# A change to a kernel

A Trainium2 kernel in raw Bass. Each change is traced through the code before it is run; then its result is given, and at the end why.

## The inputs

From the reference program:

~~~python
D_MODEL = 1024
BATCH = 1
SEQ = 256
DEPTH = 2
POOL_WIDTH = D_MODEL // 2
N_POOL_GROUPS = 4
POOL_GROUP_DIM = POOL_WIDTH // N_POOL_GROUPS
POOL_WINDOWS = (2, 4, 8, 16)
HGRN_WIDTH = D_MODEL // 2
HGRN_EXPAND = 128
HGRN_HEADS = HGRN_WIDTH // HGRN_EXPAND
HGRN_HK = HGRN_HEADS * HGRN_EXPAND
HGRN_HEAD_V = HGRN_WIDTH // HGRN_HEADS
CHUNK = 64
N_BRANCHES = 2
OFF_Q = POOL_WIDTH
OFF_F = OFF_Q + HGRN_HK
OFF_I = OFF_F + HGRN_HK
OFF_G = OFF_I + HGRN_WIDTH
OFF_GATES = OFF_G + HGRN_WIDTH
IN_COLS = OFF_GATES + N_BRANCHES * D_MODEL
D_FF_DENSE = 2816
N_EXPERTS = 8
TOP_K = 2
D_FF_EXPERT = 3584
N_DENSE = (DEPTH + 1) // 2
N_MOE = DEPTH // 2
EPS = 1e-6
LB_FLOOR = 1e-30
kernel_name = "hybrid_pool_hgrn2_gated_moe_trunk"
_drawn_inputs = setup_inputs
def setup_inputs(seed: int = 0) -> dict:
    key = jax.random.key(seed)
    ks = jax.random.split(key, 24)
    f32 = jnp.float32
    def w(k, shape, fan_in):
        return jax.random.normal(k, shape, f32) * (fan_in ** -0.5)
    def gain(k, shape):
        return 1.0 + 0.05 * jax.random.normal(k, shape, f32)
    return {
        "x": jax.random.normal(ks[0], (BATCH, SEQ, D_MODEL), f32),
        "attn_norm_w": gain(ks[1], (DEPTH, D_MODEL)),
        "w_in": w(ks[2], (DEPTH, D_MODEL, IN_COLS), D_MODEL),
        "gate_bias": 0.01 * jax.random.normal(ks[3], (DEPTH, N_BRANCHES * D_MODEL), f32),
        "pool_w": w(ks[4], (DEPTH, N_POOL_GROUPS, POOL_GROUP_DIM, POOL_GROUP_DIM), POOL_GROUP_DIM),
        "pool_scale": gain(ks[5], (DEPTH, POOL_WIDTH)),
        "pool_up": w(ks[6], (DEPTH, POOL_WIDTH, D_MODEL), POOL_WIDTH),
        "hgrn_lower_bounds": 0.5 * jax.random.normal(ks[7], (DEPTH, HGRN_HK), f32),
        "hgrn_norm_w": gain(ks[8], (DEPTH, HGRN_HEAD_V)),
        "hgrn_up": w(ks[9], (DEPTH, HGRN_WIDTH, D_MODEL), HGRN_WIDTH),
        "w_out": w(ks[10], (DEPTH, D_MODEL, D_MODEL), D_MODEL),
        "ffn_norm_w": gain(ks[11], (DEPTH, D_MODEL)),
        "dense_w_gate": w(ks[12], (N_DENSE, D_MODEL, D_FF_DENSE), D_MODEL),
        "dense_w_up": w(ks[13], (N_DENSE, D_MODEL, D_FF_DENSE), D_MODEL),
        "dense_w_down": w(ks[14], (N_DENSE, D_FF_DENSE, D_MODEL), D_FF_DENSE),
        "moe_router": w(ks[15], (N_MOE, D_MODEL, N_EXPERTS), D_MODEL),
        "moe_w_gate": w(ks[16], (N_MOE, N_EXPERTS, D_MODEL, D_FF_EXPERT), D_MODEL),
        "moe_w_up": w(ks[17], (N_MOE, N_EXPERTS, D_MODEL, D_FF_EXPERT), D_MODEL),
        "moe_w_down": w(ks[18], (N_MOE, N_EXPERTS, D_FF_EXPERT, D_MODEL), D_FF_EXPERT),
        "final_norm_w": gain(ks[19], (D_MODEL,)),
    }
def setup_inputs(seed=0):
    import zlib
    import numpy as np
    out = dict(_drawn_inputs(seed))
    spreads = {}
    factors = {'gate_bias': 4.382}
    for name, (base, spread) in spreads.items():
        noise = np.random.default_rng([zlib.crc32(name.encode()), seed]).standard_normal(out[name].shape)
        drawn = base * np.exp(spread * noise) if base else spread * noise
        out[name] = __import__('jax').numpy.asarray(drawn.astype(out[name].dtype))
    for name, factor in factors.items():
        out[name] = (out[name] * factor).astype(out[name].dtype)
    return out
~~~

## The kernel

This version passes the check below. Parts that the changes do not touch are left out, as marked.

~~~python
from contextlib import ExitStack
import concourse.bass as bass
from concourse import mybir
F32 = mybir.dt.float32
F32R = mybir.dt.float32r
I32 = mybir.dt.int32
U32 = mybir.dt.uint32
ALU = mybir.AluOpType
ACT = mybir.ActivationFunctionType
AX_X = mybir.AxisListType.X
P = 128
T = 256
TH = T // P
D = 1024
KT = D // P
DEPTH = 2
HEADS = 4
POOL_TILES = 4
WINDOWS = (2, 4, 8, 16)
PAD = 16
F_DENSE = 2816
N_EXP = 8
# ... lines 23 to 28 left out
LN_EXP = "natural_log_exp_and_others"
UNIT = 2048
SPLITS = 3
POOL_QUARTERS = 2
POOL_QUARTERS_EXP = 1
GROUP = 512
GT = GROUP // P
CAP = 96
MAX_EXTRA = (2 * T) // (CAP + 1)
ITEMS = N_EXP + MAX_EXTRA
COLS = ITEMS + 1
LEVELS = ["diag", "cross"] + [64, 32, 16, 8, 4, 2, 1]
NL = len(LEVELS)
C_ATTN, C_FFN, C_BIAS, C_PSCALE, C_LB, C_HNORM, C_ROWS = 0, 16, 32, 64, 72, 80, 82
# ... lines 43 to 48 left out
DENSE = dense_groups(F_DENSE)
# ... lines 50 to 57 left out
def plan():
    jobs, units, ahead = {}, [], {}
    a_units = [0]
    def job(*key):
        jobs[key if len(key) > 1 else key[0]] = len(jobs)
        event(*key)
    def event(*key):
        ahead[key if len(key) > 1 else key[0]] = len(units) + SPLITS
    def chunk(name, l, c, parts, keys, last="job", value=None):
        for key in keys:
            job(*key)
        for part in range(parts):
            if part < parts - 1:
                a_units[0] += 1
                units.append((name, l, c, part, "unit", a_units[0]))
            else:
                units.append((name, l, c, part, last, keys[-1] if last == "job" else value))
        for key in keys:
            ahead[key] = len(units) - 1 + SPLITS
        if last == "down":
            ahead["down", c] = len(units) - 1 + SPLITS
    job("params")
    for i in range(4):
# ... lines 81 to 94 stand in the diff
        job("norm", l, 1)
        if l == 0:
            for kind, i in swiglu_order(DENSE):
# ... lines 98 to 105 left out
                else:
                    chunk("dense_d", l, i, full, [], "down", i + 1)
# ... lines 108 to 115 stand in the diff
          hgrn_norm_w, hgrn_up, w_out, ffn_norm_w, dense_w_gate, dense_w_up, dense_w_down,
          moe_router, moe_w_gate, moe_w_up, moe_w_down, final_norm_w, out):
    JOB, UNITS, AHEAD, A_LOOP = plan()
    U_LOOP = len(UNITS)
    UNIT_OF = {u[:4]: n for n, u in enumerate(UNITS)}
# ... lines 121 to 126 left out
    for kind, i, part in MOE:
# ... lines 128 to 144 left out
    with ExitStack() as ctx:
        def sb(name, shape, dt=F32):
            return ctx.enter_context(nc.sbuf_tensor(name, shape, dt))
        def sem(name):
            return ctx.enter_context(nc.semaphore(name))
# ... lines 150 to 152 left out
        xT = sb("xT", [P, KT, T])
# ... lines 154 to 158 left out
        gates_mem = sb("gates_mem", [P, 16 * T])
        G = sb("G", [P, HEADS, T])
        og_mem = sb("og_mem", [P, HEADS * T])
        v_tok = sb("v_tok", [P, TH, HEADS * P])
        e_mem = sb("e_mem", [P, 2, HEADS * T])
        score_mem = sb("score_mem", [P, 3 * 512])
        th_mem = sb("th_mem", [P, 4 * T])
        masks = sb("masks", [P, NL - 2, P])
        ident = sb("ident", [P, P])
# ... lines 168 to 170 left out
        before = sb("before", [P, P])
        scan_keep = sb("scan_keep", [P, T])
        rows = sb("rows", [C_ROWS, P])
        cols = sb("cols", [P, C_ROWS])
        half_bias = sb("half_bias", [P, 32])
        half_hnorm = sb("half_hnorm", [P, DEPTH])
        lb = sb("lb", [P, DEPTH, HEADS])
# ... lines 178 to 180 left out
        lb_tmp = sb("lb_tmp", [P, 4, HEADS])
        eps = sb("eps", [P, 1])
        poolw = sb("poolw", [P, POOL_TILES, P])
        rms_ln = sb("rms_ln", [P, T])
        rstd = sb("rstd", [P, T])
        inv_pos = sb("inv_pos", [P, POOL_TILES, PAD])
        pool_head = sb("pool_head", [P, POOL_TILES, PAD])
# ... lines 188 to 195 left out
        n_items = sb("n_items", [P, 1], I32)
        fin = sb("fin", [P, 6])
        n_zero = sb("n_zero", [P, 1])
        h_full = qk_mem[:, :].rearrange("p (k t) -> p k t", k=KT)
        sq = e_mem[:, :, :].rearrange("p a (k t) -> p (a k) t", t=T)
        qT = qk_mem[:, 0:HEADS * T].rearrange("p (h t) -> p h t", h=HEADS)
        kT = qk_mem[:, HEADS * T:].rearrange("p (h t) -> p h t", h=HEADS)
        gates = gates_mem[:, :].rearrange("p (k t) -> p k t", k=16)
        og = og_mem[:, :].rearrange("p (h t) -> p h t", h=HEADS)
        expf = e_mem[:, 0, :].rearrange("p (h t) -> p h t", h=HEADS)
        sig = e_mem[:, 1, :].rearrange("p (h t) -> p h t", h=HEADS)
        PW = POOL_TILES * (PAD + T)
        pu, pb, pc = (gates_mem[:, i * PW:(i + 1) * PW].rearrange("p (g t) -> p g t", g=POOL_TILES) for i in range(3))
# ... lines 209 to 215 stand in the diff
        x_tok = gates_mem[:, TH * D:].rearrange("p (a d) -> p a d", a=TH)
        def tiles_of(mem, n=KT, at=0):
            return mem[:, at:at + n * T].rearrange("p (k t) -> p k t", k=n)
        h_parts = tiles_of(a_hi), tiles_of(a_lo)
        mix_parts = tiles_of(b_hi, 4), tiles_of(b_lo, 4)
# ... lines 221 to 230 left out
        at = [0]
# ... lines 232 to 241 left out
        gap = scratch(TH)
        gap_e = scratch(TH)
        gap_1 = scratch(TH)
        w1 = scratch(TH)
        w2 = scratch(TH)
        hot1 = scratch(TH, 8).rearrange("p (a e) -> p a e", a=TH)
        hot2 = scratch(TH, 8).rearrange("p (a e) -> p a e", a=TH)
        wt1 = scratch(TH, 8).rearrange("p (a e) -> p a e", a=TH)
        wt2 = scratch(TH, 8).rearrange("p (a e) -> p a e", a=TH)
        chosen = scratch(TH, 8).rearrange("p (a e) -> p a e", a=TH)
        comb = scratch(TH, 8).rearrange("p (a e) -> p a e", a=TH)
# ... lines 253 to 270 left out
        job_bank = [ctx.enter_context(nc.psum_tensor(f"job_bank{i}", [P, 512], F32)) for i in range(4)]
        acc = [ctx.enter_context(nc.psum_tensor(f"acc{i}", [P, 512], F32)) for i in range(4)]
# ... lines 273 to 281 left out
        mix_hi_ready = sem("mix_hi_ready")
        mix_ready = sem("mix_ready")
        o_full_ready = sem("o_full_ready")
        o_hi_ready = sem("o_hi_ready")
        merged_full_ready = sem("merged_full_ready")
# ... lines 287 to 292 stand in the diff
        out_taken = sem("out_taken")
# ... lines 294 to 296 left out
        poolw_landed = sem("poolw_landed")
# ... lines 298 to 300 left out
        job_done = sem("job_done")
        job_taken = [sem(f"job_taken{i}") for i in range(4)]
        down_done = sem("down_done")
        lb_max_ready = sem("lb_max_ready")
        lb_exp_ready = sem("lb_exp_ready")
# ... lines 306 to 315 left out
        win_ready = sem("win_ready")
        pooled_ready = sem("pooled_ready")
# ... lines 318 to 329 left out
        gap_ready = sem("gap_ready")
        gap_exp_ready = sem("gap_exp_ready")
        chosen_ready = sem("chosen_ready")
        tables_ready = sem("tables_ready")
# ... lines 334 to 342 left out
        pool_step = sem("pool_step")
        dve_step = sem("dve_step")
        def done(eng, n):
            eng.wait_ge(job_done, n + 1)
        def taken(eng, n):
            eng.wait_ge(job_taken[n % 4], n // 4 + 1)
        def bank_free(eng, n):
            if n >= 4:
                taken(eng, n - 4)
# ... lines 352 to 375 left out
            def feed(limit):
                while fed[0] < min(limit, U_LOOP):
                    split_one(fed[0])
                    fed[0] += 1
# ... lines 380 to 382 left out
            def feed(limit):
                while fed[0] < limit:
                    c = fed[0]
                    if c < ITEM_UNITS:
                        split_item(c, it)
                    else:
                        with eng.If(n_reg > it + 1):
                            split_item(c - ITEM_UNITS, it + 1)
                    fed[0] += 1
# ... lines 392 to 397 left out
        def kf(mem, s, width=GROUP):
# ... lines 399 to 468 left out
        def _(pool):
            steps = [0]
            def step(ins):
                steps[0] += 1
                ins.then_inc(pool_step, 1)
            def settle():
                pool.wait_ge(pool_step, steps[0])
# ... lines 476 to 515 left out
            def lo_part(n, it=None):
                m = n if it is None else it * ITEM_UNITS + n
                q = UNIT // 4 * (4 - (POOL_QUARTERS if it is None else POOL_QUARTERS_EXP))
                s, b = n % RING, n % SPLITS
                pool.wait_ge(hi_done, m + 1)
                g.tensor_tensor(w_lo[:, b, q:], ring[:, s, q:], w_hi[:, b, q:].bitcast(F32), ALU.subtract
                                ).then_inc(lo_pool, 1)
# ... lines 523 to 543 left out
            pool.wait_ge(tables_ready, 1)
            n_reg = pool.value_load(n_items[0:1, 0:1], min_val=N_EXP, max_val=ITEMS)
            with pool.Fori(0, n_reg) as it:
# ... lines 547 to 552 stand in the diff
            def bank(n):
                return job_bank[n % 4]
            def hi_part(n, it=None, freed=None):
                if it is None:
                    landed_wait(act, n)
                    if n >= SPLITS:
                        unit_freed(act, n - SPLITS) if freed is None else freed()
                else:
                    landed_wait(act, n, it)
# ... lines 562 to 568 stand in the diff
                a, k0 = i // 2, 4 * (i % 2)
# ... lines 570 to 577 stand in the diff
                    ks = slice(2 * i, 2 * i + 2)
# ... lines 579 to 582 left out
                    elif l == 0:
                        for j in (i // 2, 2 + i // 2):
                            taken(act, JOB["x_in", j])
# ... lines 586 to 591 stand in the diff
                                     ).then_inc(job_taken[n % 4], 1)
                taken(act, n)
                nc.scalar.activation(rstd[:], rms_ln[:], ACT.Exp, scale=-0.5).then_inc(rstd_ready, 1)
                if (l, w) != (DEPTH - 1, 1):
# ... lines 596 to 601 stand in the diff
                done(act, n)
                nc.scalar.activation(th[:, n % 4, :], bank(n)[:, 0:T], ACT.Tanh, scale=0.5).then_inc(th_ready, 1)
            for l in range(DEPTH):
# ... lines 605 to 616 left out
                for a in range(TH):
# ... lines 618 to 620 left out
                    nc.scalar.activation(v_tok[:, a, :], bank(n)[:], ACT.Copy).then_inc(job_taken[n % 4], 1)
                for j in range(POOL_TILES):
                    n = JOB["u", l, j]
# ... lines 624 to 642 stand in the diff
                for c in range(4):
# ... lines 644 to 647 left out
                    for j in range(4 * c, 4 * c + 4):
                        n = JOB["gate", l, j]
                        feed(AHEAD["gate", l, j])
                        done(act, n)
# ... lines 652 to 661 stand in the diff
# ... lines 662 to 666 left out
                for i in range(2):
                    act.wait_ge(o_ln, 2 * l + i + 1)
                    nc.scalar.activation(e_mem[:, 0, i * 512:(i + 1) * 512], e_mem[:, 0, i * 512:(i + 1) * 512],
                                         ACT.Exp, scale=-0.5).then_inc(o_rstd_ready, 1)
                for i in range(2):
                    act.wait_ge(o_full_ready, 2 * l + i + 1)
# ... lines 673 to 680 stand in the diff
                norm(l, 1)
                if l == 0:
# ... lines 683 to 688 left out
                    for j in range(sum(DENSE)):
# ... lines 690 to 692 left out
                        if j >= 1:
# ... lines 694 to 721 stand in the diff
# ... lines 722 to 750 left out
        def _(dve):
            v = nc.vector
            steps = [0]
            def step(ins):
                steps[0] += 1
                ins.then_inc(dve_step, 1)
            def settle():
                dve.wait_ge(dve_step, steps[0])
            def bank(n):
                return job_bank[n % 4]
            def lo_part(n, it=None):
                m = n if it is None else it * ITEM_UNITS + n
                q = UNIT // 4 * (4 - (POOL_QUARTERS if it is None else POOL_QUARTERS_EXP))
                s, b = n % RING, n % SPLITS
                dve.wait_ge(hi_done, m + 1)
                v.tensor_tensor(w_lo[:, b, 0:q], ring[:, s, 0:q], w_hi[:, b, 0:q].bitcast(F32), ALU.subtract
                                ).then_inc(lo_dve, 1)
            def lo_of(parts, full, at):
                return v.tensor_tensor(parts[1][at], full, parts[0][at].bitcast(F32), ALU.subtract)
# ... lines 770 to 804 left out
# ... lines 805 to 811 stand in the diff
                def lo(k):
                    dve.wait_ge(h_hi_ready, at + k + 1)
                    sl = (slice(None), k, slice(None))
                    lo_of(h_parts, h_full[sl], sl).then_inc(h_ready, 1)
                for k in range(KT):
                    c = (C_FFN if w else C_ATTN) + KT * l + k
                    v.scalar_tensor_tensor(out=h_full[:, k, :], in0=xT[:, k, :], scalar=cols[:, c:c + 1], in1=rstd[:],
                                           op0=ALU.mult, op1=ALU.mult).then_inc(h_full_ready, 1)
                    if k >= 1 and not last:
# ... lines 821 to 829 stand in the diff
            for l in range(DEPTH):
                norm(l, 0)
# ... lines 832 to 838 stand in the diff
# ... lines 839 to 843 left out
                    v.scalar_tensor_tensor(out=kT[:, j, :], in0=expf[:, j, :], scalar=half_one_lb[:, l, j:j + 1],
# ... lines 845 to 856 stand in the diff
                    v.tensor_tensor_scan(G[:, j, :], scan_keep[:], sig[:, j, :], 0.0, ALU.mult, ALU.add
                                         ).then_inc(gsum_ready, 1)
                dve.wait_ge(gsum_ready, HEADS * (l + 1))
# ... lines 860 to 881 left out
                def take(lev):
# ... lines 883 to 892 left out
                    for a in range(TH):
# ... lines 894 to 898 left out
# ... lines 899 to 927 stand in the diff
# ... lines 928 to 932 left out
# ... lines 933 to 939 stand in the diff
                        feed(AHEAD[name, l, i] - (i < 2))
                        done(dve, n)
                        g = gates_mem[:, first * T + i * 512:first * T + (i + 1) * 512]
# ... lines 943 to 951 stand in the diff
                    step(v.scalar_tensor_tensor(out=o_full[:, i * 512:(i + 1) * 512], in0=acc[i][:],
# ... lines 953 to 955 left out
                for i in range(2):
                    part = o_full[:, i * 512:(i + 1) * 512]
                    v.tensor_tensor(part, part, og_mem[:, i * 512:(i + 1) * 512], ALU.mult).then_inc(o_full_ready, 1)
                for i in range(2):
                    dve.wait_ge(o_hi_ready, 2 * l + i + 1)
# ... lines 961 to 966 stand in the diff
                    lo_of(merged_parts, gates[sl], sl).then_inc(merged_ready, 1)
# ... lines 968 to 985 left out
                if l == 0:
# ... lines 987 to 1006 left out
                    for i in range(4):
# ... lines 1008 to 1013 stand in the diff
            taken(dve, n)
# ... lines 1015 to 1023 left out
            for a in range(TH):
                step(v.tensor_scalar(hot1[:, a, :], iota_e[:], top_f[:, a, 0:1], None, ALU.is_equal))
# ... lines 1026 to 1043 stand in the diff
            step(v.tensor_scalar(rank1, bank(n)[:, 0:16].rearrange("p (a e) -> p a e", a=TH), 1.0, None, ALU.add))
            v.tensor_copy(count, bank(n)[:, 16:24]).then_inc(job_taken[n % 4], 1)
# ... lines 1046 to 1053 left out
            step(v.tensor_tensor(over, over1, over2, ALU.add))
# ... lines 1055 to 1060 stand in the diff
                                        op1=ALU.subtract))
# ... lines 1062 to 1101 left out
            def tokens_lo(first):
                for i in range(2):
                    dve.wait_ge(xe_hi_ready, first + (i + 1))
# ... lines 1105 to 1112 stand in the diff
            dve.wait_ge(xe_ready, 2)
            v.memset(gap, 0.0).then_inc(pair_taken[1], 1)
# ... lines 1115 to 1162 left out
        def _(pe):
            def bank(n):
                return job_bank[n % 4]
# ... lines 1166 to 1192 left out
            def norm(l, w):
                n = JOB["norm", l, w]
                bank_free(pe, n)
                for k in range(KT):
                    if k % 2 == 0:
                        pe.wait_ge(sq_ready, KT // 2 * (2 * l + w) + k // 2 + 1)
# ... lines 1199 to 1205 stand in the diff
                    b = split(name, l, c, part)
# ... lines 1207 to 1212 stand in the diff
                            kk = part * per + k
                            if h_wait and j == 0:
# ... lines 1215 to 1219 left out
                        if part == parts - 1 and name != "dense_g":
# ... lines 1221 to 1234 stand in the diff
                            ds = slice((2 * i + h) * P, (2 * i + h + 1) * P)
                            for k in range(2):
                                kk = 2 * part + k
                                mm = three(bank(n)[:, h * T:(h + 1) * T], ((hi[:, k, ds], lo[:, k, ds]),
                                                                           (src[0][:, kk, :], src[1][:, kk, :])),
                                           kk == 0 and h == 0, kk == 3, skip_group_check=True)
                        if part == 1:
                            mm.then_inc(job_done, 1)
                    if part == 0:
                        mm.then_inc(unit_done, 1)
            def level(l, lev):
                if lev >= 2:
                    pe.wait_ge(level_taken, 2 * (NL * l + lev - 1))
                if LEVELS[lev] != "diag":
                    pe.wait_ge(scaled_ready, 2 * ((NL - 1) * l + lev))
                e = e_mem[:, lev % 2, :].rearrange("p (h t) -> p h t", h=HEADS)
                pair = acc[2 * (lev % 2)], acc[2 * (lev % 2) + 1]
                for hd in range(HEADS):
                    for a in range(1 if LEVELS[lev] == "cross" else TH):
                        ts = slice(a * P, (a + 1) * P)
                        if LEVELS[lev] == "diag":
                            s_op, t_op = kT[:, hd, ts], qT[:, hd, ts]
                        elif LEVELS[lev] == "cross":
                            s_op, t_op = e[:, hd, 0:P], e[:, hd, P:T]
                        else:
                            s_op, t_op = e[:, hd, ts], e[:, hd, ts]
                        mm = nc.tensor.matmul(pair[a][:, hd * P:(hd + 1) * P], s_op, t_op, start=True, stop=True)
                mm.then_inc(level_done, 1)
            for l in range(DEPTH):
# ... lines 1264 to 1269 left out
                for part in range(2):
                    b = split("v", l, 0, part)
                    for a in range(TH):
# ... lines 1273 to 1280 left out
                        if part == 1:
# ... lines 1282 to 1296 stand in the diff
                        for q in range(HEADS):
                            taken(pe, JOB["q", l, q])
# ... lines 1299 to 1306 stand in the diff
                for hd in range(HEADS):
# ... lines 1308 to 1311 left out
                    nc.tensor.matmul(o_b, v_tok[:, 0, hs], score_x[:, hd, :], start=True, stop=False)
# ... lines 1313 to 1322 stand in the diff
                    project("w_out", l, c, [("w_out", l, 4 * c + j) for j in range(4)], merged_parts,
                            h_wait=(lambda k: pe.wait_ge(merged_ready, 4 * l + k // 2 + 1)) if c == 0 else None)
# ... lines 1325 to 1352 left out
            for a in range(TH):
                for k in range(KT):
                    if a == 0:
                        pe.wait_ge(h_full_ready, KT * (2 * DEPTH - 1) + k + 1)
# ... lines 1357 to 1371 stand in the diff
            pe.wait_ge(chosen_ready, 1)
            b = bank(n)
            nc.tensor.matmul(b[:, 0:8], before[:], chosen[:, 0, :], start=True, stop=True)
            nc.tensor.matmul(b[:, 8:16], ones[:], chosen[:, 0, :], start=True, stop=False)
# ... lines 1376 to 1381 stand in the diff
                        mm = nc.tensor.matmul(job_bank[2 + k // 4][:, (k % 4) * CAP:(k % 4 + 1) * CAP],
# ... lines 1383 to 1387 left out
            for n in range(len(JOB) - 4, len(JOB)):
# ... lines 1389 to 1394 stand in the diff
                def split_i(kind, i, part):
# ... lines 1396 to 1476 left out
~~~

## The check

Each version is built for the chip and then run in the instruction-level simulator with its race detector on. The run must end, and the outputs must be finite and agree with the reference within bounds. A version can fail by a data race, a semaphore race, a deadlock, NaN or inf, wrong values, a read of memory that it has not written, or a refusal by the build. The simulator fills memory that was never written with NaN and refuses most reads of bytes that still belong to an earlier tile.

## Change 1, to the kernel above

~~~diff
--- before.py
+++ after.py
@@ -81,14 +81,16 @@
         job("x_in", i)
     for l in range(DEPTH):
         job("norm", l, 0)
-        for name, n in (("f", 4), ("q", 4), ("v", 2), ("u", 4), ("g", 4)):
+        for name, n in (("f", 4), ("q", 4), ("v", 2), ("u", 4)):
             chunk(name, l, 0, 2, [(name, l, j) for j in range(n)])
-        for j in range(POOL_TILES):
-            job("mix", l, j)
         for c in range(4):
             chunk("gate", l, c, 2, [("gate", l, 4 * c + j) for j in range(4)])
+            if c == 0:
+                for j in range(POOL_TILES):
+                    job("mix", l, j)
+        chunk("g", l, 0, 2, [("g", l, j) for j in range(4)])
+        event("o", l)
         chunk("pool_up", l, 0, 2, [("y_pool", l, j) for j in range(4)])
-        event("o", l)
         chunk("hgrn_up", l, 0, 2, [("y_hgrn", l, j) for j in range(4)])
         for c in range(2):
             chunk("w_out", l, c, 2, [("w_out", l, 4 * c + j) for j in range(4)])
@@ -108,8 +110,6 @@
     job("logits")
     for i in range(4):
         job("h_tok", i)
-    for i in range(4):
-        job("x_tok", i)
     job("ranks")
     return jobs, units, ahead, a_units[0]
 def build(nc, x, attn_norm_w, w_in, gate_bias, pool_w, pool_scale, pool_up, hgrn_lower_bounds,
@@ -209,7 +209,7 @@
         th = th_mem[:, :].rearrange("p (b t) -> p b t", b=4)
         score = score_mem[:, 0:TH * HEADS * P].rearrange("p (a h t) -> p a h t", a=TH, h=HEADS)
         score_x = score_mem[:, 1024:1536].rearrange("p (h t) -> p h t", h=HEADS)
-        mixed = score_mem[:, 0:POOL_TILES * T].rearrange("p (g t) -> p g t", g=POOL_TILES)
+        mixed = og_mem[:, :].rearrange("p (g t) -> p g t", g=POOL_TILES)
         o_sq = th_mem
         o_full = e_mem[:, 1, :]
         h_tok = gates_mem[:, 0:TH * D].rearrange("p (a d) -> p a d", a=TH)
@@ -287,6 +287,8 @@
         merged_hi_ready = sem("merged_hi_ready")
         hid_hi_ready = sem("hid_hi_ready")
         hid_ready = sem("hid_ready")
+        x_tok_done = sem("x_tok_done")
+        x_tok_taken = sem("x_tok_taken")
         turned = sem("turned")
         xe_hi_ready = sem("xe_hi_ready")
         xe_ready = sem("xe_ready")
@@ -547,6 +549,7 @@
                 feeder_i(pool, it, n_reg, lambda c, i: lo_part(U_LOOP + c, i))(ITEM_UNITS + SPLITS)
         @block.scalar
         def _(act):
+            nc.scalar.preload_act_table_set(LN_EXP)
             act.dma_start(poolw[:], pool_w[0].rearrange("g c d -> c g d")).then_inc(poolw_landed, 16)
             act.dma_start(router[:], moe_router[0].rearrange("(k p) e -> p k e", p=P)).then_inc(router_landed, 16)
             act.wait_ge(consts, 1)
@@ -562,7 +565,6 @@
                     unit_freed_i(act, n - U_LOOP - SPLITS, it)
                 nc.scalar.activation(w_hi[:, n % SPLITS, :], ring[:, n % RING, :], ACT.Copy).then_inc(hi_done, 1)
             feed = feeder(act, hi_part)
-            feed(SPLITS)
             for i in range(4):
                 n = JOB["x_in", i]
                 done(act, n)
@@ -570,8 +572,6 @@
                 nc.scalar.activation(xT[:, k0:k0 + 4, a * P:(a + 1) * P],
                                      bank(n)[:].rearrange("p (k t) -> p k t", k=4), ACT.Copy
                                      ).then_inc(job_taken[n % 4], 1)
-            act.wait_ge(lb_max_ready, 1)
-            nc.scalar.activation(lb_tmp[:, 0:2, :], lb[:, :, :], ACT.Exp).then_inc(lb_exp_ready, 1)
             def norm(l, w):
                 nc.scalar.preload_act_table_set(LN_EXP)
                 for i in range(KT // 2):
@@ -586,6 +586,10 @@
                     else:
                         act.wait_ge(x_ready, i + 1)
                     nc.scalar.activation(sq[:, ks, :], xT[:, ks, :], ACT.Square).then_inc(sq_ready, 1)
+                if (l, w) == (0, 0):
+                    act.wait_ge(lb_max_ready, 1)
+                    nc.scalar.activation(lb_tmp[:, 0:2, :], lb[:, :, :], ACT.Exp).then_inc(lb_exp_ready, 1)
+                    feed(1)
                 n = JOB["norm", l, w]
                 done(act, n)
                 nc.scalar.activation(rms_ln[:], bank(n)[:, 0:T], ACT.Ln, bias=eps[:, 0:1]
@@ -596,6 +600,8 @@
                     for k in range(KT):
                         act.wait_ge(h_full_ready, KT * (2 * l + w) + k + 1)
                         nc.scalar.activation(h_parts[0][:, k, :], h_full[:, k, :], ACT.Copy).then_inc(h_hi_ready, 1)
+                        if (l, w, k) == (0, 0, 3):
+                            feed(2)
             def tanh_half(*key):
                 n = JOB[key]
                 feed(AHEAD[key])
@@ -624,19 +630,6 @@
                     feed(AHEAD["u", l, j])
                     done(act, n)
                     nc.scalar.activation(pu[:, j, PAD:], bank(n)[:, 0:T], ACT.Copy).then_inc(job_taken[n % 4], 1)
-                for j in range(HEADS):
-                    tanh_half("g", l, j)
-                for j in range(POOL_TILES):
-                    n = JOB["mix", l, j]
-                    c = C_PSCALE + POOL_TILES * l + j
-                    done(act, n)
-                    nc.scalar.activation(mixed[:, j, :], bank(n)[:, 0:T], ACT.Copy, scale=cols[:, c:c + 1]
-                                         ).then_inc(job_taken[n % 4], 1)
-                if l + 1 < DEPTH:
-                    act.dma_start(poolw[:], pool_w[l + 1].rearrange("g c d -> c g d")).then_inc(poolw_landed, 16)
-                for j in range(POOL_TILES):
-                    taken(act, JOB["mix", l, j])
-                    nc.scalar.activation(mix_parts[0][:, j, :], mixed[:, j, :], ACT.Copy).then_inc(mix_hi_ready, 1)
                 def level_exp(lev):
                     act.wait_ge(arg_ready, 2 * ((NL - 1) * l + lev))
                     nc.scalar.activation(e_mem[:, lev % 2, :], e_mem[:, lev % 2, :], ACT.Exp).then_inc(exp_ready, 1)
@@ -652,10 +645,26 @@
                         nc.scalar.activation(gates[:, j, :], bank(n)[:, 0:T], ACT.Tanh, scale=0.5,
                                              bias=half_bias[:, 16 * l + j:16 * l + j + 1]
                                              ).then_inc(job_taken[n % 4], 1)
-                feed(UNIT_OF["pool_up", l, 0, 0] + SPLITS)
+                    if c == 0:
+                        for j in range(POOL_TILES):
+                            n = JOB["mix", l, j]
+                            c = C_PSCALE + POOL_TILES * l + j
+                            done(act, n)
+                            nc.scalar.activation(mixed[:, j, :], bank(n)[:, 0:T], ACT.Copy, scale=cols[:, c:c + 1]
+                                                 ).then_inc(job_taken[n % 4], 1)
+                        if l + 1 < DEPTH:
+                            act.dma_start(poolw[:], pool_w[l + 1].rearrange("g c d -> c g d")).then_inc(poolw_landed, 16)
+                        for j in range(POOL_TILES):
+                            taken(act, JOB["mix", l, j])
+                            nc.scalar.activation(mix_parts[0][:, j, :], mixed[:, j, :], ACT.Copy).then_inc(mix_hi_ready, 1)
+                feed(UNIT_OF["g", l, 0, 0] + SPLITS)
                 level_exp(NL - 1)
+                for j in range(HEADS):
+                    tanh_half("g", l, j)
                 nc.scalar.preload_act_table_set(LN_EXP)
                 feed(AHEAD["o", l])
+                for j in range(HEADS):
+                    taken(act, JOB["g", l, j])
                 for i in range(2):
                     act.wait_ge(o_done, 2 * l + i + 1)
                     nc.scalar.activation(o_sq[:, i * 512:(i + 1) * 512], acc[i][:], ACT.Square
@@ -673,8 +682,10 @@
                     nc.scalar.activation(o_parts[0][:, 2 * i:2 * i + 2, :],
                                          o_full[:, i * 512:(i + 1) * 512].rearrange("p (h t) -> p h t", h=2), ACT.Copy
                                          ).then_inc(o_hi_ready, 1)
-                feed(AHEAD["y_hgrn", l, 0])
+                feed(AHEAD["y_hgrn", l, 0] - 1)
                 for i in range(4):
+                    if i == 1:
+                        feed(AHEAD["y_hgrn", l, 0])
                     act.wait_ge(merged_full_ready, 4 * l + i + 1)
                     nc.scalar.activation(merged_parts[0][:, 2 * i:2 * i + 2, :], gates[:, 2 * i:2 * i + 2, :], ACT.Copy
                                          ).then_inc(merged_hi_ready, 1)
@@ -694,28 +705,31 @@
                             hid_hi(j - 1)
                     hid_hi(sum(DENSE) - 1)
                     feed(AHEAD["down", len(DENSE) - 1])
-            for name, dst in (("h_tok", h_tok), ("x_tok", x_tok)):
-                for i in range(4):
-                    n = JOB[name, i]
-                    done(act, n)
-                    nc.scalar.activation(dst[:, i // 2, (i % 2) * 512:(i % 2) * 512 + 512], bank(n)[:], ACT.Copy
-                                         ).then_inc(job_taken[n % 4], 1)
-                if name == "h_tok":
-                    act.wait_ge(gap_ready, 1)
-                    nc.scalar.activation(gap_e, gap, ACT.Exp).then_inc(gap_exp_ready, 1)
+            for c in range(SPLITS):
+                hi_part(U_LOOP + c)
+            for i in range(4):
+                n = JOB["h_tok", i]
+                done(act, n)
+                nc.scalar.activation(h_tok[:, i // 2, (i % 2) * 512:(i % 2) * 512 + 512], bank(n)[:], ACT.Copy
+                                     ).then_inc(job_taken[n % 4], 1)
+            act.wait_ge(gap_ready, 1)
+            nc.scalar.activation(gap_e, gap, ACT.Exp).then_inc(gap_exp_ready, 1)
+            nc.scalar.preload_act_table(ACT.Tanh)
+            for i in range(4):
+                act.wait_ge(x_tok_done, i + 1)
+                nc.scalar.activation(x_tok[:, i // 2, (i % 2) * 512:(i % 2) * 512 + 512], acc[i][:], ACT.Copy
+                                     ).then_inc(x_tok_taken, 1)
             act.dma_start(qk_mem[:, 0:D], final_norm_w.rearrange("(o d) -> o d", o=1).to_broadcast([P, D])
                           ).then_inc(fnw_landed, 16)
-            act.wait_ge(tables_ready, 1)
-            n_reg = act.value_load(n_items[0:1, 0:1], min_val=N_EXP, max_val=ITEMS)
             def tokens_hi():
                 for i in range(2):
                     nc.scalar.activation(xe_parts[0][:, 4 * i:4 * i + 4, :],
                                          job_bank[2 + i][:, 0:4 * CAP].rearrange("p (k c) -> p k c", k=4), ACT.Copy
                                          ).then_inc(xe_hi_ready, 1)
-            for c in range(SPLITS):
-                hi_part(U_LOOP + c)
             act.wait_ge(pair_done, 1)
             tokens_hi()
+            act.wait_ge(tables_ready, 1)
+            n_reg = act.value_load(n_items[0:1, 0:1], min_val=N_EXP, max_val=ITEMS)
             with act.Fori(0, n_reg) as it:
                 feed_i = feeder_i(act, it, n_reg, lambda c, i: hi_part(U_LOOP + c, i))
                 def hidden_hi(i):
@@ -805,7 +819,7 @@
             v.tensor_scalar(half_one_lb[:], one_lb[:], 0.5, None, ALU.mult).then_inc(params_ready, 1)
             def norm(l, w):
                 if (l, w) == (0, 0):
-                    feed(SPLITS)
+                    feed(1)
                 dve.wait_ge(rstd_ready, 2 * l + w + 1)
                 last = (l, w) == (DEPTH - 1, 1)
                 at = KT * (2 * l + w)
@@ -821,9 +835,9 @@
                         lo(k - 1)
                 if not last:
                     lo(KT - 1)
-            def twice_silu(dst, name, l, j):
+            def twice_silu(dst, name, l, j, ahead=0):
                 n = JOB[name, l, j]
-                feed(AHEAD[name, l, j])
+                feed(AHEAD[name, l, j] - ahead)
                 dve.wait_ge(th_ready, TH_OF[name, l, j] + 1)
                 v.scalar_tensor_tensor(out=dst, in0=th[:, n % 4, :], scalar=1.0, in1=bank(n)[:, 0:T],
                                        op0=ALU.add, op1=ALU.mult).then_inc(job_taken[n % 4], 1)
@@ -832,7 +846,7 @@
                 if l == 0:
                     dve.wait_ge(params_ready, 1)
                     dve.wait_ge(consts, 2)
-                for j in range(HEADS):
+                def forget(j):
                     feed(AHEAD["f", l, j])
                     taken(dve, JOB["f", l, j])
                     step(v.tensor_scalar(expf[:, j, :], expf[:, j, :], EXP_CEIL, None, ALU.min))
@@ -845,12 +859,14 @@
                                            in1=sig[:, j, :], op0=ALU.mult, op1=ALU.mult).then_inc(key_ready, 1)
                     v.tensor_scalar(sig[:, j, :], sig[:, j, :], one_lb[:, l, j:j + 1], lb_floor[:, l, j:j + 1],
                                     ALU.mult, ALU.add).then_inc(forget_ready, 1)
-                    if j % 2:
-                        feed(AHEAD["q", l, 0] - (j == 1))
                 for k in range(KT):
                     dve.wait_ge(h_ready, KT * 2 * l + k + 1)
+                for j in range(HEADS - 1):
+                    forget(j)
+                feed(AHEAD["q", l, 0] - 1)
                 for j in range(HEADS):
-                    twice_silu(qT[:, j, :], "q", l, j)
+                    twice_silu(qT[:, j, :], "q", l, j, ahead=1)
+                forget(HEADS - 1)
                 feed(AHEAD["q", l, 3] + 1)
                 dve.wait_ge(logf_ready, l + 1)
                 for j in range(HEADS):
@@ -899,29 +915,22 @@
                         ins.then_inc(level_taken, 1)
                 arguments(1)
                 feed(AHEAD["u", l, 3])
-                dve.wait_ge(win_ready, l + 1)
-                step(v.tensor_tensor(pool_head[:, 0::2, :], pb[:, 0::2, PAD:2 * PAD], inv_pos[:, 0::2, :], ALU.mult))
-                step(v.tensor_tensor(pool_head[:, 1::2, :], pc[:, 1::2, PAD:2 * PAD], inv_pos[:, 1::2, :], ALU.mult))
-                settle()
-                v.tensor_tensor(pu[:, :, PAD:2 * PAD], pool_head[:], pu[:, :, PAD:2 * PAD], ALU.subtract
-                                ).then_inc(pooled_ready, 1)
-                for g, w in enumerate(WINDOWS):
-                    src = (pb, pc)[g % 2]
-                    v.scalar_tensor_tensor(out=pu[:, g, 2 * PAD:], in0=src[:, g, 2 * PAD:], scalar=1.0 / w,
-                                           in1=pu[:, g, 2 * PAD:], op0=ALU.mult, op1=ALU.subtract
-                                           ).then_inc(pooled_ready, 1)
-                for j in range(HEADS):
-                    twice_silu(og[:, j, :], "g", l, j)
-                for j in range(POOL_TILES):
-                    dve.wait_ge(mix_hi_ready, POOL_TILES * l + j + 1)
-                    sl = (slice(None), j, slice(None))
-                    lo_of(mix_parts, mixed[sl], sl).then_inc(mix_ready, 1)
-                dve.wait_ge(mix_ready, POOL_TILES * (l + 1))
+                def pooled():
+                    dve.wait_ge(win_ready, l + 1)
+                    step(v.tensor_tensor(pool_head[:, 0::2, :], pb[:, 0::2, PAD:2 * PAD], inv_pos[:, 0::2, :], ALU.mult))
+                    step(v.tensor_tensor(pool_head[:, 1::2, :], pc[:, 1::2, PAD:2 * PAD], inv_pos[:, 1::2, :], ALU.mult))
+                    settle()
+                    v.tensor_tensor(pu[:, :, PAD:2 * PAD], pool_head[:], pu[:, :, PAD:2 * PAD], ALU.subtract
+                                    ).then_inc(pooled_ready, 1)
+                    for g, w in enumerate(WINDOWS):
+                        src = (pb, pc)[g % 2]
+                        v.scalar_tensor_tensor(out=pu[:, g, 2 * PAD:], in0=src[:, g, 2 * PAD:], scalar=1.0 / w,
+                                               in1=pu[:, g, 2 * PAD:], op0=ALU.mult, op1=ALU.subtract
+                                               ).then_inc(pooled_ready, 1)
                 for j in range(HEADS):
                     taken(dve, JOB["q", l, j])
-                    taken(dve, JOB["g", l, j])
                 for c in range(5):
-                    first = UNIT_OF["gate", l, c, 0] if c < 4 else UNIT_OF["pool_up", l, 0, 0]
+                    first = UNIT_OF["gate", l, c, 0] if c < 4 else UNIT_OF["g", l, 0, 0]
                     if c > 0:
                         arguments(2 * c)
                         if 2 * c + 1 < NL:
@@ -933,7 +942,20 @@
                     if 2 * c + 1 < NL:
                         scale_qk(2 * c + 1)
                         feed(first + 1 + SPLITS)
+                    if c == 0:
+                        pooled()
+                    if c == 2:
+                        for j in range(POOL_TILES):
+                            dve.wait_ge(mix_hi_ready, POOL_TILES * l + j + 1)
+                            sl = (slice(None), j, slice(None))
+                            lo_of(mix_parts, mixed[sl], sl).then_inc(mix_ready, 1)
                 take(NL - 1)
+                dve.wait_ge(mix_ready, POOL_TILES * (l + 1))
+                for j in range(HEADS):
+                    twice_silu(og[:, j, :], "g", l, j)
+                for j in range(HEADS):
+                    taken(dve, JOB["g", l, j])
+                feed(AHEAD["o", l])
                 def twice_gated(name, first):
                     for i in range(4):
                         n = JOB[name, l, i]
@@ -943,9 +965,6 @@
                         v.scalar_tensor_tensor(out=g, in0=g, scalar=1.0, in1=bank(n)[:], op0=ALU.add, op1=ALU.mult
                                                ).then_inc(job_taken[n % 4], 1)
                         yield i
-                for _ in twice_gated("y_pool", 0):
-                    pass
-                feed(AHEAD["o", l])
                 for i in range(2):
                     dve.wait_ge(o_sq_ready, 2 * l + i + 1)
                     dve.wait_ge(o_rstd_ready, 2 * l + i + 1)
@@ -961,6 +980,8 @@
                     sl = (slice(None), slice(2 * i, 2 * i + 2), slice(None))
                     lo_of(o_parts, o_full[:, i * 512:(i + 1) * 512].rearrange("p (h t) -> p h t", h=2), sl
                           ).then_inc(o_ready, 1)
+                for _ in twice_gated("y_pool", 0):
+                    pass
                 def merged_lo(i):
                     dve.wait_ge(merged_hi_ready, 4 * l + i + 1)
                     sl = (slice(None), slice(2 * i, 2 * i + 2), slice(None))
@@ -1008,6 +1029,8 @@
                         v.tensor_tensor(xT[:, 2 * i:2 * i + 2, :], acc[i][:].rearrange("p (d t) -> p d t", d=2),
                                         xT[:, 2 * i:2 * i + 2, :], ALU.add).then_inc(x_ready, 1)
                     dve.wait_ge(x_ready, 4)
+            lo_part(U_LOOP)
+            lo_part(U_LOOP + 1)
             n = JOB["logits"]
             done(dve, n)
             v.tensor_copy(lg, bank(n)[:, 0:16].rearrange("p (a e) -> p a e", a=TH)).then_inc(job_taken[n % 4], 1)
@@ -1026,18 +1049,7 @@
                 step(v.tensor_scalar(hot2[:, a, :], iota_e[:], top_f[:, a, 1:2], None, ALU.is_equal))
             settle()
             v.tensor_tensor(chosen, hot1, hot2, ALU.add).then_inc(chosen_ready, 1)
-            dve.wait_ge(gap_exp_ready, 1)
-            step(v.tensor_scalar(gap_1, gap_e, 1.0, None, ALU.add))
-            settle()
-            step(v.reciprocal(w1, gap_1))
-            settle()
-            step(v.tensor_tensor(w2, w1, gap_e, ALU.mult))
-            settle()
-            for a in range(TH):
-                step(v.tensor_scalar(wt1[:, a, :], hot1[:, a, :], w1[:, a:a + 1], None, ALU.mult))
-                step(v.tensor_scalar(wt2[:, a, :], hot2[:, a, :], w2[:, a:a + 1], None, ALU.mult))
-            settle()
-            step(v.tensor_tensor(comb, wt1, wt2, ALU.add))
+            lo_part(U_LOOP + 2)
             step(v.memset(ones8, 1.0))
             n = JOB["ranks"]
             done(dve, n)
@@ -1055,6 +1067,18 @@
             settle()
             for a in range(TH):
                 v.tensor_scalar(sel[:, a, :], iota_c[:], rank1[:, a, 0:1], None, ALU.is_equal).then_inc(sel_ready, 1)
+            dve.wait_ge(gap_exp_ready, 1)
+            step(v.tensor_scalar(gap_1, gap_e, 1.0, None, ALU.add))
+            settle()
+            step(v.reciprocal(w1, gap_1))
+            settle()
+            step(v.tensor_tensor(w2, w1, gap_e, ALU.mult))
+            settle()
+            for a in range(TH):
+                step(v.tensor_scalar(wt1[:, a, :], hot1[:, a, :], w1[:, a:a + 1], None, ALU.mult))
+                step(v.tensor_scalar(wt2[:, a, :], hot2[:, a, :], w2[:, a:a + 1], None, ALU.mult))
+            settle()
+            step(v.tensor_tensor(comb, wt1, wt2, ALU.add))
             step(v.tensor_tensor_scan(cum, ones8, over, 0.0, ALU.mult, ALU.add))
             settle()
             step(v.scalar_tensor_tensor(out=start, in0=cum, scalar=float(N_EXP), in1=over, op0=ALU.add,
@@ -1105,8 +1129,6 @@
                     sl = (slice(None), slice(4 * i, 4 * i + 4), slice(None))
                     lo_of(xe_parts, job_bank[2 + i][:, 0:4 * CAP].rearrange("p (k c) -> p k c", k=4), sl
                           ).then_inc(xe_ready, 1)
-            for c in range(SPLITS):
-                lo_part(U_LOOP + c)
             v.memset(sel_wT[:, 0, :], 0.0).then_inc(pair_taken[0], 1)
             v.memset(sel_wT[:, 1, :], 0.0).then_inc(out_taken, 4)
             tokens_lo(0)
@@ -1199,7 +1221,7 @@
                     mm = nc.tensor.matmul(bank(n)[:, 0:T], mean_d[:], sq[:, k, :], start=(k == 0), stop=(k == KT - 1))
                 mm.then_inc(job_done, 1)
                 keep_warm(8)
-            def project(name, l, c, keys, src, width=GROUP, at=0, h_wait=None, free=True, kts=KT):
+            def project(name, l, c, keys, src, width=GROUP, at=0, h_wait=None, free=True, kts=KT, between={}):
                 per = UNIT // width
                 parts = kts // per
                 for part in range(parts):
@@ -1207,6 +1229,8 @@
                     hi, lo = kf(w_hi, b, width), kf(w_lo, b, width)
                     for j, key in enumerate(keys):
                         n = JOB[key]
+                        if (part, j) in between:
+                            between[part, j]()
                         if part == 0 and free:
                             bank_free(pe, n)
                         for k in range(per):
@@ -1221,14 +1245,14 @@
                             mm.then_inc(job_done, 1)
                     if part < parts - 1 or name == "dense_g":
                         mm.then_inc(unit_done, 1)
-            def project_up(name, l, key, src, between=None):
+            def project_up(name, l, key, src, between={}):
                 for part in range(2):
-                    if part == 1 and between:
-                        between()
                     b = split(name, l, 0, part)
                     hi, lo = fd(w_hi, b), fd(w_lo, b)
                     for i in range(4):
                         n = JOB[key, l, i]
+                        if (part, i) in between:
+                            between[part, i]()
                         if part == 0:
                             bank_free(pe, n)
                         for h in range(2):
@@ -1282,15 +1306,7 @@
                             mm.then_inc(job_done, 1)
                     if part == 0:
                         mm.then_inc(unit_done, 1)
-                for name in "ug":
-                    project(name, l, 0, [(name, l, j) for j in range(4)], h_parts)
-                pe.wait_ge(pooled_ready, 5 * (l + 1))
-                pe.wait_ge(poolw_landed, 16 * (l + 1))
-                for g in range(POOL_TILES):
-                    n = JOB["mix", l, g]
-                    bank_free(pe, n)
-                    nc.tensor.matmul(bank(n)[:, 0:T], poolw[:, g, :], pu[:, g, PAD:], start=True, stop=True
-                                     ).then_inc(job_done, 1)
+                project("u", l, 0, [("u", l, j) for j in range(4)], h_parts)
                 for c in range(4):
                     project("gate", l, c, [("gate", l, 4 * c + j) for j in range(4)], h_parts)
                     if c == 0:
@@ -1299,8 +1315,15 @@
                         pe.wait_ge(key_ready, HEADS * (l + 1))
                     level(l, 2 * c)
                     level(l, 2 * c + 1)
-                pe.wait_ge(mix_ready, POOL_TILES * (l + 1))
-                project_up("pool_up", l, "y_pool", mix_parts, between=lambda: level(l, NL - 1))
+                    if c == 0:
+                        pe.wait_ge(pooled_ready, 5 * (l + 1))
+                        pe.wait_ge(poolw_landed, 16 * (l + 1))
+                        for g in range(POOL_TILES):
+                            n = JOB["mix", l, g]
+                            bank_free(pe, n)
+                            nc.tensor.matmul(bank(n)[:, 0:T], poolw[:, g, :], pu[:, g, PAD:], start=True, stop=True
+                                             ).then_inc(job_done, 1)
+                project("g", l, 0, [("g", l, j) for j in range(4)], h_parts, between={(1, 0): lambda: level(l, NL - 1)})
                 pe.wait_ge(level_taken, 2 * NL * (l + 1))
                 for j in range(TH):
                     taken(pe, JOB["v", l, j])
@@ -1313,10 +1336,13 @@
                     mm = nc.tensor.matmul(o_b, v_tok[:, 1, hs], score[:, 1, hd, :], start=False, stop=True)
                     if hd % 2:
                         mm.then_inc(o_done, 1)
-                for i in range(2):
+                def o_mean(i):
                     pe.wait_ge(o_sq_ready, 2 * l + i + 1)
                     nc.tensor.matmul(acc[2 + i][:], mean_h[:], o_sq[:, i * 512:(i + 1) * 512], start=True, stop=True
                                      ).then_inc(o_mean_done, 1)
+                pe.wait_ge(mix_ready, POOL_TILES * (l + 1))
+                project_up("pool_up", l, "y_pool", mix_parts,
+                           between={(0, 2): lambda: o_mean(0), (0, 3): lambda: o_mean(1)})
                 pe.wait_ge(o_ready, 2 * (l + 1))
                 project_up("hgrn_up", l, "y_hgrn", o_parts)
                 for c in range(2):
@@ -1357,15 +1383,16 @@
                     mm = nc.tensor.matmul(bank(n)[:, a * N_EXP:(a + 1) * N_EXP], h_full[:, k, a * P:(a + 1) * P],
                                           router[:, k, :], start=(k == 0), stop=(k == KT - 1))
             mm.then_inc(job_done, 1)
-            for name, src in (("h_tok", h_full), ("x_tok", xT)):
-                for i in range(4):
-                    n = JOB[name, i]
-                    bank_free(pe, n)
-                    for k in range(4):
-                        kk = (i % 2) * 4 + k
-                        mm = nc.tensor.transpose(bank(n)[:, k * P:(k + 1) * P],
-                                                 src[:, kk, (i // 2) * P:(i // 2 + 1) * P], ident[:])
-                    mm.then_inc(job_done, 1)
+            def token_major(dst, src, i):
+                for k in range(4):
+                    kk = (i % 2) * 4 + k
+                    mm = nc.tensor.transpose(dst[:, k * P:(k + 1) * P],
+                                             src[:, kk, (i // 2) * P:(i // 2 + 1) * P], ident[:])
+                return mm
+            for i in range(4):
+                n = JOB["h_tok", i]
+                bank_free(pe, n)
+                token_major(bank(n), h_full, i).then_inc(job_done, 1)
             n = JOB["ranks"]
             bank_free(pe, n)
             pe.wait_ge(consts, 2)
@@ -1376,6 +1403,8 @@
             nc.tensor.matmul(b[:, 8:16], before[:], chosen[:, 1, :], start=False, stop=True)
             nc.tensor.matmul(b[:, 16:24], ones[:], chosen[:, 0, :], start=True, stop=False)
             nc.tensor.matmul(b[:, 16:24], ones[:], chosen[:, 1, :], start=False, stop=True).then_inc(job_done, 1)
+            for i in range(4):
+                token_major(acc[i], xT, i).then_inc(x_tok_done, 1)
             def gather():
                 for k in range(KT):
                     for a in range(TH):
@@ -1389,6 +1418,7 @@
                 taken(pe, n)
             pe.wait_ge(sel_ready, TH)
             gather()
+            pe.wait_ge(x_tok_taken, 4)
             pe.wait_ge(tables_ready, 1)
             n_reg = pe.value_load(n_items[0:1, 0:1], min_val=N_EXP, max_val=ITEMS)
             with pe.Fori(0, n_reg) as it:
~~~

### Trace

1. The hunks in order.
- plan: "g" moves behind the gates, "mix" behind gate group 0, event "o" before "pool_up", and the x_tok jobs go.
- `mixed` moves from `score_mem` to `og_mem`.
- New semaphores `x_tok_done` and `x_tok_taken`.
- ACT: an early table preload, `feed(SPLITS)` becomes feed(1) and feed(2), and the lower-bound Exp moves into norm.
- ACT: g tanh and the mix copies move. The mix copies now follow the gate tanh of c == 0.
- ACT: y_hgrn feed is split. The tail moves unit splits, the x_tok copies from `acc` and the value_load.
- DVE: `forget(j)` is made a function, with j=3 after q. `pooled()` goes into c == 0, the mix lo parts into c == 2, and g silu after the levels.
- DVE: y_pool goes behind o. The tail moves lo_parts and the weight arithmetic.
- PE: project and project_up take a `between` dict. "mix" goes after levels 0 and 1, g after the levels, and o_mean inside pool_up. x_tok goes to `acc`.

2. Job numbering. `done` waits `job_done` at n + 1, so PE order must equal plan order. Plan: u, gate 0..3, mix 0..3, gate 4..15, g, y_pool, y_hgrn. PE: `project("u")`, gate c=0, levels 0 and 1, mix, gate c=1..3, g with `level(l, NL - 1)` at (1, 0), the o matmuls, pool_up, hgrn_up. The orders agree. Each bank's `job_taken` rises once per job, and a bank is reused only after the previous take, so n//4 counts line up.

3. `c` on ACT. Inside `if c == 0:` the mix loop sets `c = C_PSCALE + ...` (64 for l=0, j=0). Nothing after it in that pass reads c, and the outer `for c in range(4)` sets it again. The clobbering is harmless.

4. `mixed` in `og_mem`. ACT writes it, then reads it for the hi parts after `taken(act, JOB["mix", l, j])`; DVE reads it at c == 2. The g silu writes `og` only after `dve.wait_ge(mix_ready, POOL_TILES * (l + 1))`. In layer 1 the ACT write comes after its wait on `o_full_ready` of layer 0, whose increments sit on the DVE reads of og_mem. Ordered.

5. `th_mem`. The g tanh of job n reuses slot n % 4 after q. `done(act, n)` follows PE's `bank_free`, whose count contains the DVE take of q in that bank. `o_sq` overwrites th_mem after four `taken(act, JOB["g", l, j])`. Closed.

6. Does moving the gates ahead of mix disturb the pooling buffers? The declarations are `gates = gates_mem[:, :].rearrange("p (k t) -> p k t", k=16)` and `pu, pb, pc = (gates_mem[:, i * PW:(i + 1) * PW]...)`, with PW = 4 * (16 + 256) = 1088. So pu is elements 0..1087 per partition, pb 1088..2175, pc 2176..3263. gates[:, j, :] is 256*j..256*j+255. Gate tiles 0..3 cover 0..1023, inside pu.

7. Writers of those elements in the new order. ACT at c=0 runs, for j=0..3, `done(act, n)` and then `nc.scalar.activation(gates[:, j, :], ...Tanh...)`. After those four writes it takes the mix jobs. In the old code ACT took all four mix jobs with `done(act, n)` before the first gate tanh, so PE had finished reading pu. That wait is now behind the gate writes.

8. Readers in the new order. DVE `pooled()` reads `pu[:, :, PAD:2 * PAD]` and `pu[:, g, 2 * PAD:]` and writes them back. PE reads `poolw[:, g, :], pu[:, g, PAD:]` in the mix matmul. For g=0 that is elements 16..271, tile 0 and part of tile 1.

9. Does anything hold the ACT gate write behind `pooled()`? `done` on gate 0 needs PE's gate c=0, which needs u jobs taken (by ACT itself), h_parts and split units. None of these waits on `pooled_ready`; PE's `pooled_ready` wait comes after level 1, later than the gate matmuls. The lines at the top of ACT's c loop (644 to 647) are left out, and are not guessed at.

10. Does anything hold `pooled()` behind the gate writes? Before it DVE runs `feed(first + 1 + SPLITS)`, so it waits for hi_done of unit first + 3. ACT makes that unit in `feed(AHEAD["gate", l, j])`, whose value is first + 1 + 3, before the first gate tanh. DVE can thus be in `pooled()` while ACT writes tile 0, 1, 2 or 3. `win_ready` comes from the windows and needs no gate. The Trainium skill's overview page says engines run in parallel and synchronize only through semaphores, and that unsynced concurrent access to the same memory is a real hazard. The two accesses have no printed order.

11. Could a hidden wait on pooled_ready rescue it? PE's mix g does `bank_free(pe, n)`, which is taken of gate job g, an increment attached to the ACT tanh that wrote gates[:, g, :]. So mix 0 reads elements 16..271 after tanh 0 has written 0..255. With such a wait, the mix matmul would read tanh values in place of pooled ones; without one, DVE and ACT race. Mix 0 against the ACT write of tile 1 (256..511) is also unordered, since mix 0 waits only for the take of gate 0.

12. Remaining DVE places. `forget(3)` after q reads expf and sig tile 3, which q does not touch. The q feed at AHEAD - 1 reaches the unit after q's second part, so PE can finish q. No cycle appears.

13. o_mean. At (0, 2), PE waits for o_sq. ACT needs o_done and the taken g, both before pool_up. acc[2], acc[3] were freed by the wait at `2 * NL * (l + 1)`. DVE waits for o_rstd before taking y_pool, while y_pool part 0 uses banks freed by g. PE reaches `o_ready` without y_pool takes. No deadlock.

14. x_tok. The transposes go to acc[0..3] after ranks, and DVE's x_ready reads of acc precede them through the norm chain. ACT's copies are followed by PE's `x_tok_taken` wait at 4. x_tok lies at elements 2048 on, away from h_tok.

15. Weighing. The gate tanh of c = 0 lands in pu, which DVE is still rewriting and PE still reads. It occurs first in layer 0, ahead of any output. The detector should report unordered ACT writes against DVE or PE accesses of gates_mem. Wrong values would follow in any case but are found only at the end. Forecast: a data race on gates_mem between gate tiles and pu.

Verdict before the run: it fails with a data race (chance of passing: 4 in 100).

### Result

The version failed with a data race.

~~~text
RaceCondition: Single-core race (core 0)
WRITE(gates_mem) without proper synchronization with prior op READ(gates_mem) which is Pool instruction #57, but this WRITE is only synchronized with Pool instructions through #53.
Prior Instruction I-1056 :  PL TensorTensor wait:S[pool_step]>=39 out=[dt.float32@gates_mem_set+1104:[[4096, 128], [272, 4], [1, 256]]] in=[dt.float32@gates_mem_set+16:[[4096, 128], [272, 4], [1, 256]], dt.float32@gates_mem_set+15:[[4096, 128], [272, 4], [1, 256]]] op=AluOpType.add  update:S[pool_step]++1
Current Instruction I-1556 : ACT Activation wait:S[job_done]>=21 out=[dt.float32@gates_mem_set:[[4096, 128], [1, 256]]] in=[dt.float32@job_bank0_set:[[512, 128], [1, 256]], dt.float32@half_bias_set:[[32, 128], [1, 1]], 0.5, 0] func=ActivationFunctionType.Tanh  update:S[job_taken0]++1
~~~

## Trying a fix

Steps 6, 7 and 9 found it: ACT I-1556, the gate 0 tanh, writes `gates_mem` 0..255 with Pool ordered only through #53, while Pool #57 (I-1056) adds from `pu` at offsets 15 and 16. A repair must hold group 0 outside `pu` until mix ends; `th_mem` fits four tiles.

~~~diff
--- before.py
+++ after.py
@@ -643,5 +643,5 @@
                         feed(AHEAD["gate", l, j])
                         done(act, n)
-                        nc.scalar.activation(gates[:, j, :], bank(n)[:, 0:T], ACT.Tanh, scale=0.5,
+                        nc.scalar.activation((th if c == 0 else gates)[:, j, :], bank(n)[:, 0:T], ACT.Tanh, scale=0.5,
                                              bias=half_bias[:, 16 * l + j:16 * l + j + 1]
                                              ).then_inc(job_taken[n % 4], 1)
@@ -656,4 +656,6 @@
                             act.dma_start(poolw[:], pool_w[l + 1].rearrange("g c d -> c g d")).then_inc(poolw_landed, 16)
                         for j in range(POOL_TILES):
+                            taken(act, JOB["gate", l, j])
+                            nc.scalar.activation(gates[:, j, :], th[:, j, :], ACT.Copy)
                             taken(act, JOB["mix", l, j])
                             nc.scalar.activation(mix_parts[0][:, j, :], mixed[:, j, :], ACT.Copy).then_inc(mix_hi_ready, 1)
~~~

The u jobs' bank waits cover all q takes, so `th` is free when gate 0 finishes. The copies follow all four mix `done` waits and precede `mix_hi_ready`, which DVE awaits before y_pool; g tanh comes later. No space or semaphore count changes, bank takes stay put, and the four added waits are for ACT's own earlier gate tanh, so no cycle is added. A left-out use of `th_mem`, or another fault hidden by the first, remains possible; passing is the likelier outcome. Chance of passing: 77 in 100.

The patched version passed the check.

The passing run confirms that group 0, kept in `th` until the mix jobs are done, closes the overlap with `pu`, with no second fault behind it. That is a cure in the simulator; the patched version was not run on a chip. No bank take moves and no part of the change is given up. The price is four more ACT copies in each layer, and use of `th_mem` from the first gate tanh until those copies are done. The "must" in the try is too strict: the starting kernel, which ran the mix jobs before the gates, closed the same overlap without it. The run did not test the two edits apart.

## Why change 1 failed

The deciding rule is from the Trainium skill's overview page: engines run in parallel and are ordered only by semaphores.

In the starting kernel, ACT took all four mix jobs with `done(act, n)` before the first gate tanh. PE issued those jobs after `pooled_ready`, which DVE raised after `win_ready`, so Pool's window sums had finished too. The Pool lines that raise `win_ready` are left out; the passing runs of the starting and the patched kernel agree with this reading. The diff put that chain behind the writes of gate tiles 0..3.

The code settles harm on a chip: tanh 0 lands before mix 0 reads 16..271, so pooling data is lost in any order.

The trace in hindsight. Steps 6 and 7 decided it: the overlap of gate tiles 0..3 with `pu`, and the mix `done` wait now behind the writes. The fault was found, but the reported partner was missed.
- Step 8, under "Readers in the new order", names only DVE and PE. Pool's window sums read `pu` as well, and that read is the one reported.
- Step 15 expected "unordered ACT writes against DVE or PE accesses of gates_mem". The message gives ACT against a Pool read.

Step 10's "needs no gate" for `win_ready` rested on left-out Pool lines. Step 9 admitted the gap at the top of ACT's gate loop; the message shows that nothing there orders the write behind Pool's read. The PE and DVE pairs were not reported. In the patched version the copies into tiles 0..3 follow all four mix `done` waits, which order them behind those accesses as well.

To carry over. When a job group is moved ahead of another, compare the element ranges of all views on the shared buffer, and list every engine that still reads the older view, Pool included. Then find the wait that used to stand before the new first write.
